# A change to a kernel

A Trainium2 kernel in Tile. Each change is traced through the code before it is run; then its result is given, and at the end why.

## The inputs

From the reference program:

~~~python
D_MODEL = 1024
BATCH = 1
SEQ = 1024
DEPTH = 1
CHUNK = 64
HEAD_SIZE = 64
D_RWKV = D_MODEL
N_RWKV_HEADS = D_RWKV // HEAD_SIZE
D_CONV = D_MODEL
CONV_WIDTH = 31
D_DECAY_LORA = 64
D_AAA_LORA = 64
D_GATE_LORA = 128
D_FF = 4 * D_MODEL
N_BRANCHES = 2
RMS_EPS = 1e-6
LN_EPS = 1e-5
GN_EPS = 64e-5
DECAY_OFFSET = 0.5
COL_RKV = 3 * D_RWKV
COL_GLU = 2 * D_CONV
COL_GATE = N_BRANCHES * D_MODEL
IN_COLS = COL_RKV + COL_GLU + COL_GATE
kernel_name = "hybrid_rwkv7_conformer_gated_block"
_drawn_inputs = setup_inputs
def setup_inputs(seed: int = 0) -> dict:
    key = jax.random.key(seed)
    ks = iter(jax.random.split(key, 40))
    L = DEPTH
    f32 = jnp.float32
    def nrm(shape, scale):
        return jax.random.normal(next(ks), shape, f32) * scale
    def unif(shape, lo, hi):
        return jax.random.uniform(next(ks), shape, f32, minval=lo, maxval=hi)
    return {
        "x": nrm((BATCH, SEQ, D_MODEL), 1.0),
        "norm_mix_g": 1.0 + nrm((L, D_MODEL), 0.05),
        "w_in": nrm((L, D_MODEL, IN_COLS), D_MODEL ** -0.5),
        "b_gate": nrm((L, COL_GATE), 0.1),
        "mu_rkv": unif((L, COL_RKV), 0.0, 1.0),
        "mu_lora": unif((L, 3, D_MODEL), 0.0, 1.0),
        "decay_w0": unif((L, D_RWKV), -3.0, 2.0),
        "decay_w1": nrm((L, D_MODEL, D_DECAY_LORA), D_MODEL ** -0.5),
        "decay_w2": nrm((L, D_DECAY_LORA, D_RWKV), 0.1),
        "aaa_a0": nrm((L, D_RWKV), 0.1),
        "aaa_a1": nrm((L, D_MODEL, D_AAA_LORA), D_MODEL ** -0.5),
        "aaa_a2": nrm((L, D_AAA_LORA, D_RWKV), 0.5 * D_AAA_LORA ** -0.5),
        "gate_g1": nrm((L, D_MODEL, D_GATE_LORA), D_MODEL ** -0.5),
        "gate_g2": nrm((L, D_GATE_LORA, D_RWKV), D_GATE_LORA ** -0.5),
        "k_k": 0.85 + nrm((L, D_RWKV), 0.05),
        "k_a": 1.0 + nrm((L, D_RWKV), 0.05),
        "r_k": nrm((L, N_RWKV_HEADS, HEAD_SIZE), 0.1),
        "ln_x_g": 1.0 + nrm((L, D_RWKV), 0.05),
        "ln_x_b": nrm((L, D_RWKV), 0.02),
        "w_rwkv_proj": nrm((L, D_RWKV, D_MODEL), D_RWKV ** -0.5),
        "conv_w": nrm((L, CONV_WIDTH, D_CONV), CONV_WIDTH ** -0.5),
        "conv_b": nrm((L, D_CONV), 0.02),
        "conv_ln_g": 1.0 + nrm((L, D_CONV), 0.05),
        "conv_ln_b": nrm((L, D_CONV), 0.02),
        "w_conv_proj": nrm((L, D_CONV, D_MODEL), D_CONV ** -0.5),
        "w_out": nrm((L, D_MODEL, D_MODEL), D_MODEL ** -0.5),
        "norm_ff_g": 1.0 + nrm((L, D_MODEL), 0.05),
        "w_ff1": nrm((L, D_MODEL, D_FF), D_MODEL ** -0.5),
        "w_ff2": nrm((L, D_FF, D_MODEL), 0.5 * D_FF ** -0.5),
        "norm_final_g": 1.0 + nrm((D_MODEL,), 0.05),
    }
def setup_inputs(seed=0):
    import zlib
    import numpy as np
    out = dict(_drawn_inputs(seed))
    spreads = {}
    factors = {'b_gate': 3.61,
     'aaa_a0': 4.065,
     'k_k': 46.693,
     'k_a': 3.643,
     'ln_x_g': 4.235,
     'ln_x_b': 8.0,
     'conv_b': 4.549,
     'conv_ln_g': 3.055,
     'conv_ln_b': 8.0,
     'norm_ff_g': 3.24}
    for name, (base, spread) in spreads.items():
        noise = np.random.default_rng([zlib.crc32(name.encode()), seed]).standard_normal(out[name].shape)
        drawn = base * np.exp(spread * noise) if base else spread * noise
        out[name] = __import__('jax').numpy.asarray(drawn.astype(out[name].dtype))
    for name, factor in factors.items():
        out[name] = (out[name] * factor).astype(out[name].dtype)
    return out
~~~

## The kernel

This version passes the check below. Parts that the changes do not touch are left out, as marked.

~~~python
import math
from contextlib import ExitStack
import numpy as np
import concourse.bass as bass
import concourse.tile as tile
from concourse import mybir
from concourse._compat import with_exitstack
F32 = mybir.dt.float32
F32R = mybir.dt.float32r
AF = mybir.ActivationFunctionType
ALU = mybir.AluOpType
PSUM = bass.MemoryType.PSUM
DRAM = bass.MemoryType.DRAM
P = 128
T = 1024
NK = 8
SEG = 512
NSEG = 2
NCH = 8
CW = 31
TICK = 1850.0
GAP = 2000.0
DSHARE = 0.95
NT = 24
W_LB = 2
W_XZ = 2
N_SUB = 2
TRACE = True
KAPPA = math.exp(-0.5)
LN2 = math.log(2.0)
RMS_EPS = 1e-6
LN_EPS = 1e-5
GN_EPS = 64e-5
VEC_NAMES = [
# ... lines 35 to 37 left out
VOFF = {n: 8 * i for i, n in enumerate(VEC_NAMES)}
NVEC = 8 * len(VEC_NAMES)
C_GM = 0
C_SM = C_GM + 128
C_M16 = C_SM + SEG
C_ID = C_M16 + 64
C_ON = C_ID + 128
NCONST = C_ON + 128
C_BO = NCONST
def make_consts():
    c = np.zeros((P, NCONST + 128), np.float32)
    r = np.arange(P)[:, None]
    s = r % 64
    t = np.arange(64)[None, :]
    c[:, C_GM : C_GM + 64] = s < t
    c[:, C_GM + 64 : C_GM + 128] = s <= t
    c[:, C_SM : C_SM + SEG] = (np.arange(SEG) % 64 != 0)[None, :]
    c[:, C_M16 : C_M16 + 64] = (s // 32 == t // 32) & (t // 16 == s // 16 + 1)
    j = np.arange(P)[None, :]
    c[:, C_ID : C_ID + P] = r == j
    c[:, C_BO : C_BO + P] = r // 64 == j // 64
# ... lines 59 to 61 left out
def tile_hybrid_block(ctx: ExitStack, tc: tile.TileContext, xT, win, wap, wcp, wop, wf1, wf2,
                      vec, convw, wa1, g1, w2a2, g2, consts, eye16, out, dbg=None):
    nc = tc.nc
    sync = nc.sync
    class Ordered:
        def __init__(self, engine, price, on):
            self.engine = engine
            self.price = price
            self.on = on
            self.last = None
            self.work = 0.0
        def __getattr__(self, name):
            f = getattr(self.engine, name)
            def issue(*a, **k):
                ins = f(*a, **k)
                self.work += self.price(*a, **k)
                if self.on:
                    if self.last is not None:
                        tc.add_manual_dep(ins.ins, self.last.name, mybir.DependencyInfo(
                            mybir.DependencyClass.NoSync, mybir.DependencyReason.DATA), reason="order")
                    self.last = ins.ins
                else:
                    self.last = None
                return ins
            return issue
    def width(ap):
        return math.prod(ap.shape[1:])
    def mm_price(o, l, r, **k):
        n = width(r) / 2.4
        if r.dtype == F32:
            n *= 2 if l.shape[0] <= 64 and width(l) <= 64 else 4
        return n
    def ew_price(*a, **k):
        return 60 + width(k["out"] if "out" in k else a[0]) / 0.96
    pe = Ordered(nc.tensor, mm_price, True)
    dve = Ordered(nc.vector, ew_price, False)
    act = Ordered(nc.scalar, ew_price, False)
    pool = Ordered(nc.gpsimd, ew_price, False)
    cp = ctx.enter_context(tc.tile_pool(name="cp", bufs=1))
    big = ctx.enter_context(tc.tile_pool(name="big", bufs=2))
    wp = ctx.enter_context(tc.tile_pool(name="wp", bufs=2))
    gp = ctx.enter_context(tc.tile_pool(name="gp", bufs=3, space=PSUM))
    lp = ctx.enter_context(tc.tile_pool(name="lp", bufs=1, space=PSUM))
    mp = ctx.enter_context(tc.tile_pool(name="mp", bufs=2, space=PSUM))
    chp = ctx.enter_context(tc.tile_pool(name="chp", bufs=1, space=PSUM))
    op = ctx.enter_context(tc.tile_pool(name="op", bufs=1, space=PSUM))
    dr = ctx.enter_context(tc.tile_pool(name="dr", bufs=1, space=DRAM))
    def dtile(name, shape):
        return dr.tile(shape, F32, tag=name, name=name)
# ... lines 111 to 116 left out
    al_d = [dtile(f"al_d{i}", [P, T]) for i in range(NK)]
    bn_d = [dtile(f"bn_d{i}", [P, T]) for i in range(NK)]
    tg_d = dtile("tg_d", [P, T])
    NSCR = 2
# ... lines 121 to 123 left out
    cst = cp.tile([P, NCONST], F32, tag="cst", name="cst")
    vt = cp.tile([P, NVEC], F32, tag="vt", name="vt")
    cw = cp.tile([P, NK, CW], F32, tag="cw", name="cw")
    nps = ExitStack()
    np_ = nps.enter_context(tc.tile_pool(name="np", bufs=1))
    xt = np_.tile([P, NK, T], F32, tag="xt", name="xt")
    for kt in range(NK):
        sync.dma_start(xt[:, kt, 0:SEG], xT[kt * P : (kt + 1) * P, 0:SEG])
    sync.dma_start(cst, consts[:, 0:NCONST])
    bones = np_.tile([P, P], F32, tag="bones", name="bones")
    sync.dma_start(bones, consts[:, C_BO : C_BO + P])
    sync.dma_start(vt, vec)
    for kt in range(NK):
# ... lines 137 to 143 left out
    bias = cp.tile([P, 2], F32, tag="bias", name="bias")
    pool.memset(bias[:, 0:1], GN_EPS)
    pool.memset(bias[:, 1:2], math.log(256.0))
    bonr = cp.tile([P, P], F32R, tag="bonr", name="bonr")
    act.activation(bonr, bones, AF.Copy)
    def v(n, i):
        return vt[:, VOFF[n] + i : VOFF[n] + i + 1]
    drv = {}
    def derive(name, src, n, s1, s2):
        t = cp.tile([P, n], F32, tag=name, name=name)
        dve.tensor_scalar(out=t, in0=vt[:, VOFF[src] : VOFF[src] + n], scalar1=s1, scalar2=s2,
                          op0=ALU.mult, op1=ALU.add)
        drv[name] = t
# ... lines 157 to 164 left out
    derive("hclb", "clb", 8, 0.5, 0.0)
    dve.tensor_scalar(out=cw, in0=cw, scalar1=0.5, scalar2=None, op0=ALU.mult)
    derive("ncb", "cb", 8, -1.0, 0.0)
    cws = cp.tile([P, NK, 16], F32, tag="cws", name="cws")
# ... lines 169 to 171 left out
    def dv(n, i):
        return drv[n][:, i : i + 1]
    def gev(name):
        return wp.tile([P, SEG], F32, tag="gev", name=name)
    nload = [0]
    def load_weight(src):
        raw = wp.tile([P, 4, P], F32, tag="raw", name="raw")
        sync.dma_start(raw, src)
        def halve():
            hi = wp.tile([P, 4, P], F32R, tag="whi", name="whi")
            lo = wp.tile([P, 4, P], F32R, tag="wlo", name="wlo")
            act.activation(hi, raw, AF.Copy)
            eng = pool if nload[0] % 2 else dve
            nload[0] += 1
            eng.tensor_tensor(out=lo, in0=raw, in1=hi.bitcast(F32), op=ALU.subtract)
            return hi, lo
        return halve
    def split(hi, lo, src, eng=None):
        act.activation(hi, src, AF.Copy)
        (eng or dve).tensor_tensor(out=lo, in0=src, in1=hi.bitcast(F32), op=ALU.subtract)
    WAIT = "wait"
    def stream(pick):
        after = []
        def halves():
            while True:
                u = pick()
                if u is None:
                    return
                if u is WAIT:
                    yield WAIT, None, None
                elif callable(u):
                    yield u, None, None
                else:
                    for kh in range(2):
                        yield u, kh, load_weight(u[0][:, 4 * kh : 4 * kh + 4, :])
        def follow():
            todo = after[:]
            after.clear()
            for f in todo:
                g = f()
                if g is not None:
                    after.append(g)
        ahead = halves()
        q = []
        def fetch():
            while len(q) < 2 and not (q and q[-1][0] is WAIT):
                e = next(ahead, None)
                if e is None:
                    return
                q.append(list(e) + [None])
        def halve_next():
            if q and q[0][1] is not None and q[0][3] is None:
                q[0][3] = q[0][2]()
        fetch()
        while True:
# ... lines 227 to 244 left out
            if kh == 0:
                ps = {s: gp.tile([P, SEG], F32, tag="g", name="g") for s in segs}
# ... lines 247 to 263 left out
    def run(units):
        todo = list(units)
        for _ in stream(lambda: todo.pop(0) if todo else None):
            pass
    def gemm(wsrc, rhs, evac, segs=(0, 1)):
        run([(wsrc, rhs, evac, segs)])
    def wview(w, m):
        return w[m].rearrange("p (k c) -> p k c", c=P)
    def rms_scale(acc, eps):
        ps = lp.tile([P, SEG], F32, tag="l", name="l")
        pe.matmul(ps, ones, acc, start=True, stop=True)
        rs = acc
        dve.tensor_scalar(out=rs, in0=ps, scalar1=eps, scalar2=None, op0=ALU.add)
        act.activation(rs, rs, AF.Ln)
        act.activation(rs, rs, AF.Exp, scale=-0.5)
        return rs
    TP = T + 2
    hhi = big.tile([P, NK, TP], F32R, tag="big", name="hhi")
    hlo = big.tile([P, NK, TP], F32R, tag="big", name="hlo")
    with nps:
        zc = np_.tile([P, NK, 2], F32, tag="zc", name="zc")
        zd = np_.tile([P, 520], F32, tag="zd", name="zd")
# ... lines 286 to 289 left out
        for s in range(NSEG):
            sl = slice(s * SEG, (s + 1) * SEG)
            acc = np_.tile([P, SEG], F32, tag="acc", name="acc", bufs=2)
            for kt in range(NK):
                sq = np_.tile([P, SEG], F32, tag="sq", name="sq", bufs=3)
# ... lines 295 to 300 left out
            for kt in range(NK):
                h = np_.tile([P, SEG], F32, tag="h", name="h", bufs=3)
# ... lines 303 to 308 left out
    def hrhs(kt, s):
        a = 1 + s * SEG
        return hhi[:, kt, a : a + SEG], hlo[:, kt, a : a + SEG]
    H0, H1 = slice(0, 64), slice(64, 128)
    with ExitStack() as st:
        sp = st.enter_context(tc.tile_pool(name="sp", bufs=1))
        tp = st.enter_context(tc.tile_pool(name="tp", bufs=5))
        rp = st.enter_context(tc.tile_pool(name="rp", bufs=3))
        qp = st.enter_context(tc.tile_pool(name="qp", bufs=4))
        def t2k(name):
            return tp.tile([P, SEG], F32, tag="t2k", name=name)
        def lps():
            return lp.tile([P, SEG], F32, tag="l", name="l")
        def ch(ap):
            return ap.rearrange("p (c t) -> p c t", t=64)
        def lora1(wsrc, mus, ncols, evac):
            ps = [gp.tile([P, SEG], F32, tag="g", name="g") for _ in range(NSEG)]
            for kh in range(2):
                raw = wp.tile([P, 4, P], F32, tag="raw", name="raw")
                sync.dma_start(raw, wsrc[:, 4 * kh : 4 * kh + 4, :])
                for cur in (True, False):
# ... lines 330 to 337 left out
                    whi = wp.tile([P, 4, P], F32R, tag="whi", name="whi")
                    wlo = wp.tile([P, 4, P], F32R, tag="wlo", name="wlo")
# ... lines 340 to 353 left out
        def zt(tag, name, dt=F32R):
            return [qp.tile([P, SEG], dt, tag=tag, name=f"{name}{i}") for i in range(NSEG)]
        def decay_and_a():
# ... lines 357 to 359 left out
            for tgt, src, hi, lo in ((sw, w2a2[0:64], H0, H1), (sa, w2a2[64:128], H1, H0)):
                for i in range(NSEG):
                    cs = slice(i * SEG, (i + 1) * SEG)
                    raw = qp.tile([P, SEG], F32, tag="pl", name="zraw")
                    sync.dma_start(raw[H0], src[:, cs])
                    sync.dma_start(raw[H1], src[:, cs])
                    full = qp.tile([P, SEG], F32R, tag="mr", name="zfull")
# ... lines 367 to 369 left out
            def ev(s, ps):
                act.activation(xw[s][H0], ps[H0], AF.Tanh)
                act.activation(xw[s][H1], ps[H1], AF.Copy)
                for r1, own, other in ((r1w, H0, H1), (r1a, H1, H0)):
                    act.activation(r1[s][own], xw[s][own], AF.Copy)
                    act.activation(r1[s][other], xw[s][own], AF.Copy)
                    dve.tensor_tensor(out=r2[s][own], in0=xw[s][own], in1=r1[s].bitcast(F32)[own],
                                      op=ALU.subtract)
            yield from lora1(wa1, [(0, 0), (1, 64)], 64, ev)
            ZA.append((sw, sa, r1w, r1a, r2))
        ZA = []
        def second_layer(_):
            sw, sa, r1w, r1a, r2 = ZA[0]
            for p in range(NK):
                i, cs = p // 4, slice((p % 4) * P, (p % 4 + 1) * P)
                for s in range(NSEG):
                    sl = slice(s * SEG, (s + 1) * SEG)
                    pss = []
                    for wt_, r1, own in ((sw, r1w, H0), (sa, r1a, H1)):
                        ps = mp.tile([P, SEG], F32, tag="m", name="za")
                        pe.matmul(ps, wt_[i][:, cs], r1[s], start=True, stop=False)
                        pe.matmul(ps, wt_[i][own, cs], r2[s][own], start=False, stop=True)
                        pss.append(ps)
                    yield
                    for ps, nm, dst in zip(pss, ("hw0", "ha0"), (z_d, al_d)):
                        t = qp.tile([P, SEG], F32, tag="pr", name="za")
                        act.activation(t, ps, AF.Tanh, bias=dv(nm, p), scale=0.5)
                        if dst is z_d:
                            dve.tensor_scalar(out=t, in0=t, scalar1=0.5, scalar2=0.5, op0=ALU.mult, op1=ALU.add)
                        sync.dma_start(dst[p][:, sl], t)
        def gate_lora():
            def ev(s, ps):
                t = gev("xg")
                act.activation(t, ps, AF.Tanh, scale=0.5)
                dve.tensor_scalar(out=t, in0=t, scalar1=0.5, scalar2=0.5, op0=ALU.mult, op1=ALU.add)
                sync.dma_start(tg_d[:, s * SEG : (s + 1) * SEG], t)
            yield from lora1(g1, [(2, 0)], 128, ev)
        RKV = {}
        def u_rkv(p, which):
            base = "rkv".index(which)
            last = sp.tile([P, 1], F32, tag="last", name="last", bufs=2)
            def evac(s, ps):
                sh = sp.tile([P, SEG + 1], F32, tag="sh", name="sh")
                if s == 0:
                    dve.memset(sh[:, 0:1], 0.0)
                else:
                    dve.tensor_copy(sh[:, 0:1], last)
                act.activation(sh[:, 1 : SEG + 1], ps, AF.Copy, scale=v("mur", 8 * base + p))
                def rest():
                    t = rp.tile([P, SEG], F32, tag=which, name=which)
                    dve.scalar_tensor_tensor(out=t, in0=ps, scalar=dv("omu", 8 * base + p),
                                             in1=sh[:, 0:SEG], op0=ALU.mult, op1=ALU.add)
                    if s == 0:
                        dve.tensor_copy(last, sh[:, SEG : SEG + 1])
                    RKV[which, NSEG * p + s] = t
                return lambda: rest
            return (wview(win, 8 * base + p), hrhs, evac, (0, 1))
        D = {}
        def parts(src):
            hi = sp.tile([P, SEG], F32R, tag="hsh", name="hsh")
            act.activation(hi, src, AF.Copy)
            lo = sp.tile([P, SEG], F32R, tag="hsl", name="hsl")
            return src, hi, lo
        def parts_lo(src, hi, lo):
            pool.tensor_tensor(out=lo, in0=src, in1=hi.bitcast(F32), op=ALU.subtract)
        def headsum(src, hi, lo):
            ps = lps()
            pe.matmul(ps, bonr, hi, start=True, stop=False)
            pe.matmul(ps, bonr, lo, start=False, stop=True)
            return ps
        def prep(i):
            p, s = divmod(i, NSEG)
            sl = slice(s * SEG, (s + 1) * SEG)
            need("k", i)
            E = D[i] = {"q": [{}, {}]}
# ... lines 445 to 447 left out
            sync.dma_start(ta, al_d[p][:, sl])
            sq = t2k("sq")
            act.activation(sq, k, AF.Square, scale=v("kk", p))
            yield
            hs = parts(sq)
            wt = sp.tile([P, NCH, 65], F32, tag="wt", name="wt")
            pool.memset(wt[:, :, 0:1], 1.0)
            yield
            parts_lo(*hs)
# ... lines 457 to 465 left out
            yield
            rn = sq
            dve.tensor_scalar(out=rn, in0=ps, scalar1=1e-24, scalar2=65536.0, op0=ALU.max, op1=ALU.mult)
            wc = E["wc"] = sp.tile([P, NCH, 1], F32, tag="wc", name="wc", bufs=3)
            pool.tensor_copy(wc, wt[:, :, 64:65])
            yield
            act.activation(rn, rn, AF.Ln)
# ... lines 473 to 482 left out
            bk = E["bk"] = sp.tile([P, NCH, 2, 64], F32, tag="bk", name="bk")
# ... lines 484 to 488 left out
            dve.tensor_tensor(out=k2, in0=k, in1=ta, op=ALU.mult)
            done.add(("k", i))
            rkk = t2k("rkk")
            dve.scalar_tensor_tensor(out=rkk, in0=r, scalar=v("rk", p), in1=k2, op0=ALU.mult, op1=ALU.mult)
# ... lines 493 to 495 left out
            def probe(q):
                qs = slice(4 * q, 4 * q + 4)
                pr = E["q"][q]["pr"] = qp.tile([P, 4, 2, 64], F32, tag="pr", name="pr")
                dve.tensor_tensor(out=pr[:, :, 0, :], in0=ch(kk)[:, qs, :], in1=wt[:, qs, 0:64], op=ALU.mult)
                dve.tensor_tensor(out=pr[:, :, 1, :], in0=ch(r)[:, qs, :], in1=wt[:, qs, 1:65], op=ALU.mult)
# ... lines 501 to 508 left out
            need("v", i)
            bn = rkk
            dve.tensor_tensor(out=bn, in0=ps, in1=RKV["v", i], op=ALU.mult)
            yield
            sync.dma_start(bn_d[p][:, sl], bn)
        def v_tm(i):
            vv = RKV["v", i]
            pv = mp.tile([P, 4, P], F32, tag="m", name="pv")
            for w in range(4):
                pe.transpose(pv[:, w, :], vv[:, w * P : (w + 1) * P], ident)
            done.add(("v", i))
            yield
            for q in range(2):
                sav = qp.tile([P, 4, P], F32, tag="sav", name="sav")
                stv = qp.tile([P, 2, 4, 64], F32, tag="stv", name="stv")
# ... lines 524 to 530 left out
                D[i]["q"][q].update(sav=sav, stv=stv)
                if i % NSEG == 0 and q == 0:
                    pool.memset(stv[0:64, 0, 0, :], 0.0)
                    pool.memset(stv[64:128, 1, 0, :], 0.0)
                yield
        def front(i, q):
            E = D[i]
            bk, Q = E["bk"], E["q"][q]
            if q == 1:
                E["probe"](1)
                done.add(("r", i))
            pt = mp.tile([P, 4, P], F32, tag="m", name="pt")
            for j in range(4):
# ... lines 544 to 546 left out
            bkt = Q["bkt"] = qp.tile([P, 4, P], F32, tag="bkt", name="bkt")
            act.activation(bkt, pt, AF.Copy)
            pl = Q["pl"] = qp.tile([P, 2, 4, 64], F32, tag="pl", name="pl")
            act.activation(pl[0:64, 0], pr[0:64, :, 0, :], AF.Copy)
            act.activation(pl[64:128, 1], pr[64:128, :, 0, :], AF.Copy)
            if q == 0:
                E["lt"] = sp.tile([P, NCH, 64], F32, tag="lt", name="lt")
            lt = E["lt"]
            if q == 1:
                yield
            mr = Q["mr"] = qp.tile([P, 2, 4, 64], F32, tag="mr", name="mr")
            qs = slice(4 * q, 4 * q + 4)
            def mk(a, rows):
                return gm[rows, a : a + 1, :].to_broadcast([rows.stop - rows.start, 4, 64])
            for h in range(2):
                rows = slice(64 * h, 64 * h + 64)
                pg = mp.tile([P, 4, P], F32, tag="m", name="pg")
# ... lines 564 to 566 left out
                yield
                act.activation(lt[rows, qs, :], pg[H0, :, 0:64], AF.Copy)
                dst = pl[H1, 0] if h == 0 else pl[H0, 1]
                dve.tensor_tensor(out=dst, in0=pg[H1, :, 0:64], in1=mk(0, H1), op=ALU.mult)
                dve.tensor_tensor(out=mr[:, h], in0=pg[:, :, 64:128], in1=mk(1, slice(0, 128)), op=ALU.mult)
        def front0(i):
            yield from front(i, 0)
        def front1(i):
            yield from front(i, 1)
        def invert(i):
            E = D[i]
            lt = E["lt"]
            sl_, sx, sz = scr_l[i % NSCR], scr_x[i % NSCR], scr_z[i % NSCR]
            def mat(d, h):
                return d.rearrange("(c h r) -> h c r", h=2, r=4160)[h][:, 0:4096].rearrange(
                    "c (s t) -> s c t", t=64)
            def blk(d):
                return d.rearrange("(q r) -> q r", r=1040)[:, 0:1024].rearrange(
                    "q (s t) -> q s t", t=64)[:, :, 0:16]
            xb = sp.tile([64, 16, 16], F32, tag="xb", name="xb")
            sync.dma_start(xb, eye16)
            for h in range(2):
                sync.dma_start(mat(sl_, h), lt[64 * h : 64 * h + 64])
            lm = sp.tile([P, NCH, 64], F32, tag="lm", name="lm")
            yield
            dve.tensor_tensor(out=lm, in0=lt, in1=m16.unsqueeze(1).to_broadcast([P, NCH, 64]), op=ALU.mult)
            lb = sp.tile([64, 16, 16], F32, tag="lb", name="lb")
            sync.dma_start(lb, blk(sl_))
            for _ in range(W_LB):
                yield
            tmp = sp.tile([64, 16, 16], F32, tag="tmpb", name="tmpb")
            for j in range(15):
                nr, ncol = 15 - j, j + 1
                lcol = lb[:, j, j + 1 : 16].unsqueeze(2).to_broadcast([64, nr, ncol])
                xrow = xb[:, j : j + 1, 0:ncol].to_broadcast([64, nr, ncol])
                pool.tensor_tensor(out=tmp[:, 0:nr, 0:ncol], in0=lcol, in1=xrow, op=ALU.mult)
                pool.tensor_tensor(out=xb[:, j + 1 : 16, 0:ncol], in0=xb[:, j + 1 : 16, 0:ncol],
                                   in1=tmp[:, 0:nr, 0:ncol], op=ALU.add)
                if j % N_SUB == N_SUB - 1:
                    yield
            zb = lb
            pool.tensor_copy(zb, xb.rearrange("q a b -> q b a"))
            sync.dma_start(blk(sx), xb)
            yield
            sync.dma_start(blk(sz), zb)
            xz = sp.tile([P, 2, NCH, 64], F32, tag="xz", name="xz")
# ... lines 613 to 624 left out
            px = mp.tile([P, NCH, 32], F32, tag="m", name="px")
            for c in range(NCH):
                for r in TOPS:
                    pe.matmul(px[r, c, :], z0[r, c, 0:32], t1[r, c, 0:32], start=True, stop=True)
# ... lines 629 to 632 left out
            z2 = E["z"] = sp.tile([P, NCH, 64], F32, tag="z2", name="z2", bufs=2)
            dve.tensor_tensor(out=z2, in0=z0, in1=pz, op=ALU.add)
            yield
            pt = mp.tile([P, NCH, 32], F32, tag="m", name="pt2")
            for c in range(NCH):
                for r, b in zip(TOPS, BOTS):
                    pe.matmul(pt[b, c, :], lt[r, c, 32:64], x0[r, c, 0:32], start=True, stop=True)
            t2 = t1[:, :, 0:32]
            for b in BOTS:
                act.activation(t2[b], pt[b], AF.Copy)
            yield
            pz2 = mp.tile([P, NCH, 32], F32, tag="m", name="pz2")
            for c in range(NCH):
                for r, b in zip(TOPS, BOTS):
                    pe.matmul(pz2[r, c, :], t2[b, c, :], z2[b, c, 32:64], start=True, stop=True)
            for r in TOPS:
                act.activation(z2[r, :, 32:64], pz2[r], AF.Copy)
        TOPS = [slice(64 * h, 64 * h + 32) for h in range(2)]
        BOTS = [slice(64 * h + 32, 64 * h + 64) for h in range(2)]
        def mm64(lhs, rhs):
            ps = mp.tile([P, NCH, 64], F32, tag="m", name="pi")
            for c in range(NCH):
                for h in range(2):
                    rows = slice(64 * h, 64 * h + 64)
                    pe.matmul(ps[rows, c, :], lhs[rows, c, :], rhs[rows, c, :], start=True, stop=True)
            return ps
        def chain(i):
            p, s = divmod(i, NSEG)
            E = D[i]
            z, wc = E["z"], E["wc"]
            hr = [H0, H1]
            po = op.tile([P, NCH, 64], F32, tag="o", name="po")
            for c in range(NCH):
                q, j = divmod(c, 4)
                Q = E["q"][q]
                pc = chp.tile([P, 3, 64], F32, tag="c", name="pc")
                ps1, ps2, ps3 = pc[:, 0], pc[:, 1], pc[:, 2]
                for h in range(2):
                    pe.matmul(ps1[hr[h]], Q["pl"][:, h, j, :], Q["stv"][:, h, j, :], start=True, stop=True)
                rs = sp.tile([P, 64], F32, tag="rsb", name="rsb", bufs=2)
                act.activation(rs, ps1, AF.Copy)
                for h in range(2):
                    pe.matmul(po[hr[h], c, :], Q["stv"][hr[h], h, j, :], Q["pr"][hr[h], j, 1, :],
                              start=True, stop=False)
                last = s == NSEG - 1 and c == NCH - 1
                if not last:
                    stw = sp.tile([P, 64], F32, tag="stw", name="stw", bufs=2)
                    for h in range(2):
                        act.activation(stw[hr[h]], Q["stv"][hr[h], h, j, :], AF.Copy,
                                       scale=wc[hr[h], c, 0:1])
                yield
                for h in range(2):
                    pe.matmul(ps2[hr[h]], z[hr[h], c, :], rs[hr[h]], start=True, stop=True)
                dve.tensor_copy(Q["sav"][0:64, j, 0:64], ps2[0:64])
                act.activation(Q["sav"][0:64, j, 64:128], ps2[64:128], AF.Copy)
                yield
                if not last:
                    for h in range(2):
                        pe.matmul(ps3[hr[h]], Q["bkt"][:, j, 64 * h : 64 * h + 64],
                                  Q["sav"][:, j, 64 * h : 64 * h + 64], start=True, stop=True)
                    if c < NCH - 1:
                        nq, nj = divmod(c + 1, 4)
                        nstv = E["q"][nq]["stv"]
                    else:
                        nj, nstv = 0, D[i + 1]["q"][0]["stv"]
                    for h in range(2):
                        dve.scalar_tensor_tensor(out=nstv[hr[h], h, nj, :], in0=ps3[hr[h]],
                                                 scalar=wc[hr[h], c, 0:1], in1=stw[hr[h]],
                                                 op0=ALU.mult, op1=ALU.add)
                for h in range(2):
                    pe.matmul(po[hr[h], c, :], Q["sav"][:, j, 64 * h : 64 * h + 64], Q["mr"][:, h, j, :],
                              start=False, stop=True)
                if c == NCH - 1:
                    o = E["o"] = sp.tile([P, SEG], F32, tag="gno", name="o")
                    act.activation(o, po.rearrange("p c t -> p (c t)"), AF.Copy)
                yield
        def group_norm(i):
            p, s = divmod(i, NSEG)
            sl = slice(s * SEG, (s + 1) * SEG)
            o = D[i]["o"]
            bn = sp.tile([P, SEG], F32, tag="gnb", name="gnb")
            sync.dma_start(bn, bn_d[p][:, sl])
            hs = parts(o)
            yield
            parts_lo(*hs)
            yield
            ps = headsum(*hs)
            yield
            dve.scalar_tensor_tensor(out=o, in0=ps, scalar=-1.0 / 64, in1=o, op0=ALU.mult, op1=ALU.add)
            yield
            sq = sp.tile([P, SEG], F32, tag="gns", name="gsq")
            act.activation(sq, o, AF.Square)
            yield
            hs = parts(sq)
            yield
            parts_lo(*hs)
            yield
            ps = headsum(*hs)
            yield
            act.activation(sq, ps, AF.Ln, scale=1.0 / 64, bias=bias[:, 0:1])
            yield
            act.activation(sq, sq, AF.Exp, scale=-0.5)
            yield
            dve.tensor_tensor(out=o, in0=o, in1=sq, op=ALU.mult)
            dve.scalar_tensor_tensor(out=o, in0=o, scalar=v("lxg", p), in1=bn, op0=ALU.mult, op1=ALU.add)
            yield
            sync.dma_start(a_d[p][:, sl], o)
        convs = []
        def glu_units(p):
            U = {}
            def ev_b(s, ps):
                U[s] = gev("thb")
                act.activation(U[s], ps, AF.Tanh, scale=0.5)
            def ev_a(s, ps):
                if s == 0:
                    while convs:
                        conv_ops(1, dve.work + TICK)
                    U["u"] = sp.tile([P, 2, 16 + SEG], F32, tag="u", name="u")
                    pool.memset(U["u"][:, :, 0:16], 0.0)
                a = 16 + s * SEG // 2
                dve.scalar_tensor_tensor(
                    out=U["u"][:, :, a : a + SEG // 2].rearrange("p a n -> p n a"),
                    in0=U[s].rearrange("p (n a) -> p n a", a=2), scalar=1.0,
                    in1=ps.rearrange("p (n a) -> p n a", a=2), op0=ALU.add, op1=ALU.mult)
                if s == NSEG - 1:
                    convs.append(conv(p, U["u"]))
            return [(wview(win, 32 + p), hrhs, ev_b, (0, 1)), (wview(win, 24 + p), hrhs, ev_a, (0, 1))]
        def conv(p, u):
            x0, x1 = u[:, 0], u[:, 1]
            def tap(x, a, start=0):
                return x[:, 16 - a : 16 - a + SEG]
            fa = sp.tile([P, SEG], F32, tag="fa", name="fa")
            fb = sp.tile([P, 1 + SEG], F32, tag="fb", name="fb")
            xs = sp.tile([P, 16 + SEG], F32, tag="xs", name="xs")
            pool.memset(fb[:, 0:1], 0.0)
            act.activation(fa, tap(x0, 0), AF.Copy, scale=cw[:, p, 30:31])
            act.activation(fb[:, 1:], tap(x1, 0), AF.Copy, scale=cw[:, p, 29:30])
            yield
            dve.tensor_tensor(out=xs, in0=x0, in1=x1, op=ALU.add)
            yield
            for a in range(1, 16):
                for f, x, w in ((fa, x0, 30 - 2 * a), (fb[:, 1:], x1, 29 - 2 * a)):
                    if w >= 0:
                        dve.scalar_tensor_tensor(out=f, in0=tap(x, a), scalar=cw[:, p, w : w + 1], in1=f,
                                                 op0=ALU.mult, op1=ALU.add)
                        yield
            y = u.rearrange("p a n -> p (a n)")[:, 0:T]
            ye = y.rearrange("p (n a) -> p a n", a=2)
            dve.scalar_tensor_tensor(out=ye[:, 0], in0=fa, scalar=v("cb", p), in1=fb[:, 0:SEG],
                                     op0=ALU.add, op1=ALU.add)
            yield
            dve.scalar_tensor_tensor(out=fa, in0=fa, scalar=dv("ncb", p), in1=fb[:, 1:],
                                     op0=ALU.add, op1=ALU.add)
            yield
            done.add(("conv", p))
            for a in range(16):
                dve.scalar_tensor_tensor(out=ye[:, 1] if a == 15 else fa, in0=tap(xs, a),
                                         scalar=cws[:, p, 15 - a : 16 - a], in1=fa,
                                         op0=ALU.mult, op1=ALU.subtract if a == 0 else ALU.add)
                yield
            sync.dma_start(c_d[p], y)
        def gate_unit(n):
            m, gi = n % NK, n // NK
            gd = (ga_d, gc_d)[gi]
            def evac(s, ps):
                t = gev("gt")
                act.activation(t, ps, AF.Tanh, scale=0.5, bias=dv("hbg", 8 * gi + m))
                sync.dma_start(gd[m][:, s * SEG : (s + 1) * SEG], t)
            return (wview(win, 40 + n), hrhs, evac, (0, 1))
        done = set()
        def passed(*names):
            return lambda: all(i < 0 or (n, i) in done for n, i in names)
        todo = [(passed(), [u_rkv(0, "k"), decay_and_a, u_rkv(0, "r"), u_rkv(0, "v"), gate_lora])]
        for p in range(NK):
            if p:
                i = NSEG * p + NSEG - 1 - 3
                todo += [(passed((n, i)), [u_rkv(p, n)]) for n in "krv"]
        todo += [(lambda p=p: p == 0 or ("conv", p - 1) in done, glu_units(p)) for p in range(NK)]
        todo += [(passed(), [gate_unit(n)]) for n in range(2 * NK)]
        now = []
        def pick():
            if not now:
                n = next((j for j, (ready, _) in enumerate(todo) if ready()), None)
                if n is None:
                    return WAIT if todo else None
                now.extend(todo.pop(n)[1])
            return now.pop(0)
        G = stream(pick)
        def large(until):
            while pe.work < until:
                e = next(G, None)
                if not e:
                    return e is not None
            return True
        def need(which, i):
            while (which, i) not in RKV:
                if TRACE: print("need", which, i)
                if not next(G):
                    raise RuntimeError((which, i))
        def conv_ops(n, until):
            while convs and n > 0 and dve.work < until:
                n -= 1
                if next(convs[0], "end") == "end":
                    convs.pop(0)
        NI = NK * NSEG
        PLAN = [(7, 2, prep), (20, 2, front0), (24, 2, front1), (29, 2, v_tm), (28, 2, invert), (29, 0, group_norm)]
        PLAN = [(t % NT, d - t // NT, f) for t, d, f in PLAN]
        while not ZA:
            next(G)
        for e in (dve, act, pool):
            e.on = True
        pe0 = pe.work
        behind = 0
        n = 0
        for i in range(-2, NI + 1):
            if i == -2:
                live = [second_layer(0)]
            for t in range(NT):
                if i == NI and t > 18:
                    continue
                n += 1
                d0 = dve.work
                if t == 0 and 0 <= i < NI:
                    live.insert(0, chain(i))
                live = [g for g in live if next(g, "end") != "end"]
                for t0, d, f in PLAN:
                    if t0 == t and 0 <= i + d < NI:
                        g = f(i + d)
                        next(g)
                        live.append(g)
                if TRACE and pe.work > pe0 + n * TICK: print("tick over", i, t, pe.work - pe0 - n * TICK)
                large(pe0 + n * TICK)
                if i == NI:
                    behind = 0
                conv_ops(2, d0 + TICK * DSHARE - behind)
                behind = max(0, behind + dve.work - d0 - TICK)
            if TRACE: print("step", i, len(todo), len(convs), pe.work-pe0-n*TICK)
        while convs or any(len(u) == 2 for _, u in todo):
            large(pe.work + TICK)
            conv_ops(2, dve.work + TICK)
        for e in (dve, act, pool):
            e.on = False
    lt_ = ctx.enter_context(tc.tile_pool(name="late", bufs=1))
    wk = ctx.enter_context(tc.tile_pool(name="wk", bufs=4))
    def wkt(name):
        return wk.tile([P, SEG], F32, tag="wk", name=name)
    def acts(name):
        return [(lt_.tile([P, T], F32R, tag="act", name=f"{name}h{i}", bufs=16),
                 lt_.tile([P, T], F32R, tag="act", name=f"{name}l{i}", bufs=16)) for i in range(NK)]
    def arhs(tiles):
        def f(kt, s):
            h, l = tiles[kt]
            return h[:, s * SEG : (s + 1) * SEG], l[:, s * SEG : (s + 1) * SEG]
        return f
    tas = ExitStack()
    ta_ = tas.enter_context(tc.tile_pool(name="ta", bufs=1))
    g2t = ta_.tile([P, T], F32, tag="g2t", name="g2t")
    sync.dma_start(g2t, g2)
    tg = ta_.tile([P, T], F32, tag="tg", name="tg")
    sync.dma_start(tg, tg_d)
    A = acts("a")
    for s in range(NSEG):
        for kt in range(NK):
            sl = slice(s * SEG, (s + 1) * SEG)
            large(pe.work + GAP)
            y3 = wkt("y3")
            sync.dma_start(y3, a_d[kt][:, sl])
            ps = lp.tile([P, SEG], F32, tag="l", name="l")
            pe.matmul(ps, g2t[:, kt * P : (kt + 1) * P], tg[:, sl], start=True, stop=True)
            dve.scalar_tensor_tensor(out=y3, in0=y3, scalar=v("lxb", kt), in1=ps, op0=ALU.add, op1=ALU.mult)
            split(A[kt][0][:, sl], A[kt][1][:, sl], y3)
    while large(pe.work + 1):
        pass
    mean = [None, None]
    for s in range(NSEG):
        sl = slice(s * SEG, (s + 1) * SEG)
        acc = lt_.tile([P, SEG], F32, tag="cmean", name="cmean", bufs=2)
        for kt in range(NK):
            c = wkt("cl")
            if kt == 0:
                sync.dma_start(acc, c_d[kt][:, sl])
            else:
                sync.dma_start(c, c_d[kt][:, sl])
                dve.tensor_tensor(out=acc, in0=acc, in1=c, op=ALU.add)
        ps = lp.tile([P, SEG], F32, tag="l", name="l")
        pe.matmul(ps, ones, acc, start=True, stop=True)
        act.activation(acc, ps, AF.Copy)
        mean[s] = acc
    crs = [None, None]
    for s in range(NSEG):
        sl = slice(s * SEG, (s + 1) * SEG)
        acc = lt_.tile([P, SEG], F32, tag="cvar", name="cvar", bufs=2)
        for kt in range(NK):
            c = wkt("cl")
            sync.dma_start(c, c_d[kt][:, sl])
            dve.tensor_tensor(out=c, in0=c, in1=mean[s], op=ALU.subtract)
            if kt == 0:
                act.activation(acc, c, AF.Square)
            else:
                act.activation(c, c, AF.Square)
                dve.tensor_tensor(out=acc, in0=acc, in1=c, op=ALU.add)
        crs[s] = rms_scale(acc, LN_EPS)
    chi = big.tile([P, NK, TP], F32R, tag="big", name="chi")
    clo = big.tile([P, NK, TP], F32R, tag="big", name="clo")
    def ev_pa(m):
        def f(s, ps):
            sl = slice(s * SEG, (s + 1) * SEG)
            g = wkt("ga")
            sync.dma_start(g, ga_d[m][:, sl])
            dve.scalar_tensor_tensor(out=g, in0=g, scalar=1.0, in1=ps, op0=ALU.add, op1=ALU.mult)
            sync.dma_start(y_d[m][:, sl], g)
        return f
    def conv_act(kt, s):
        sl = slice(s * SEG, (s + 1) * SEG)
        c = wkt("cn")
        sync.dma_start(c, c_d[kt][:, sl])
        dve.tensor_tensor(out=c, in0=c, in1=mean[s], op=ALU.subtract)
        dve.tensor_tensor(out=c, in0=c, in1=crs[s], op=ALU.mult)
        th = wkt("cth")
        act.activation(th, c, AF.Tanh, scale=dv("hclg", kt), bias=dv("hclb", kt))
        act.activation(c, c, AF.Identity, scale=v("clg", kt), bias=v("clb", kt))
        dve.scalar_tensor_tensor(out=c, in0=th, scalar=1.0, in1=c, op0=ALU.add, op1=ALU.mult)
        split(chi[:, kt, sl], clo[:, kt, sl], c, pool)
    for m in range(NK):
        gemm(wview(wap, m), arhs(A), ev_pa(m))
        conv_act(m, 0)
        conv_act(m, 1)
    Y = acts("y")
    def ev_pc(m):
        def f(s, ps):
            sl = slice(s * SEG, (s + 1) * SEG)
            g = wkt("gc")
            sync.dma_start(g, gc_d[m][:, sl])
            ya = wkt("ya")
            sync.dma_start(ya, y_d[m][:, sl])
            dve.scalar_tensor_tensor(out=g, in0=g, scalar=1.0, in1=ps, op0=ALU.add, op1=ALU.mult)
            dve.scalar_tensor_tensor(out=g, in0=g, scalar=0.5, in1=ya, op0=ALU.mult, op1=ALU.add)
            split(Y[m][0][:, sl], Y[m][1][:, sl], g)
        return f
    def crhs(kt, s):
        return chi[:, kt, s * SEG : (s + 1) * SEG], clo[:, kt, s * SEG : (s + 1) * SEG]
# ... lines 974 to 976 left out
    xp = ctx.enter_context(tc.tile_pool(name="xp", bufs=1))
    x1 = [xp.tile([P, T], F32, tag=f"x1_{m}", name=f"x1_{m}") for m in range(NK)]
    nacc = [lt_.tile([P, SEG], F32, tag="cvar", name=f"nacc{s}", bufs=2) for s in range(NSEG)]
    def add_square(s, m, acc, src):
        if m == 0:
            act.activation(acc, src, AF.Square)
        else:
            t = wkt("sq")
            act.activation(t, src, AF.Square)
            dve.tensor_tensor(out=acc, in0=acc, in1=t, op=ALU.add)
    def ev_x1(m):
        def f(s, ps):
            sl = slice(s * SEG, (s + 1) * SEG)
            t = wkt("xr")
            sync.dma_start(t, xT[m * P : (m + 1) * P, sl])
            dve.scalar_tensor_tensor(out=x1[m][:, sl], in0=ps, scalar=0.5, in1=t, op0=ALU.mult, op1=ALU.add)
            add_square(s, m, nacc[s], x1[m][:, sl])
        return f
    h2h = big.tile([P, NK, TP], F32R, tag="big", name="h2h")
    h2l = big.tile([P, NK, TP], F32R, tag="big", name="h2l")
    for s in range(NSEG):
        for m in range(NK):
            gemm(wview(wop, m), arhs(Y), ev_x1(m), segs=(s,))
        rs = rms_scale(nacc[s], RMS_EPS)
        sl = slice(s * SEG, (s + 1) * SEG)
        for kt in range(NK):
            t = wkt("h2")
            dve.scalar_tensor_tensor(out=t, in0=x1[kt][:, sl], scalar=v("nff", kt), in1=rs,
                                     op0=ALU.mult, op1=ALU.mult)
            split(h2h[:, kt, sl], h2l[:, kt, sl], t, dve if kt % 2 else pool)
    def h2rhs(kt, s):
        return h2h[:, kt, s * SEG : (s + 1) * SEG], h2l[:, kt, s * SEG : (s + 1) * SEG]
    NG = 4
    for g in range(NG):
        Fh = acts(f"f{g}_")
        def ev_f(i):
            def f(s, ps):
                sl = slice(s * SEG, (s + 1) * SEG)
                t = wkt("fr")
                act.activation(t, ps, AF.Relu)
                act.activation(t, t, AF.Square)
                split(Fh[i][0][:, sl], Fh[i][1][:, sl], t)
            return f
        for i in range(NK):
            gemm(wview(wf1, 8 * g + i), h2rhs, ev_f(i))
        lastg = g == NG - 1
        fa = [lt_.tile([P, SEG], F32, tag="cmean", name=f"fa{s}", bufs=2) for s in range(NSEG)] if lastg else None
        def ev_2(m):
            def f(s, ps):
                sl = slice(s * SEG, (s + 1) * SEG)
                dve.tensor_tensor(out=x1[m][:, sl], in0=x1[m][:, sl], in1=ps, op=ALU.add)
                if lastg:
                    add_square(s, m, fa[s], x1[m][:, sl])
            return f
        if not lastg:
            for m in range(NK):
                gemm(wview(wf2, 8 * g + m), arhs(Fh), ev_2(m))
        else:
            for s in range(NSEG):
                for m in range(NK):
                    gemm(wview(wf2, 8 * g + m), arhs(Fh), ev_2(m), segs=(s,))
                rs = rms_scale(fa[s], RMS_EPS)
                sl = slice(s * SEG, (s + 1) * SEG)
                for m in range(NK):
                    t = wkt("ot")
                    dve.scalar_tensor_tensor(out=t, in0=x1[m][:, sl], scalar=v("nfin", m), in1=rs,
                                             op0=ALU.mult, op1=ALU.mult)
# ... lines 1044 to 1049 left out
    def wl(w):
        k, m = w.shape
        return c(w.reshape(k // 1024, 8, P, m // P, P).transpose(0, 3, 2, 1, 4)).reshape(-1, P, 1024)
    def cols(a):
        return np.asarray(a).reshape(-1, P).T
    def kw(w):
        return w.reshape(8, P, w.shape[1]).transpose(1, 0, 2)
    def a(z):
        return np.asarray(z)
# ... lines 1059 to 1074 left out
def kernel(**inputs):
    import concourse.bacc as bacc
    from concourse.bass_utils import run_bass_kernel_spmd
    arrays = host_arrays(**inputs)
    nc = bacc.Bacc("TRN2", target_bir_lowering=False, num_devices=1)
    args = [nc.dram_tensor(n, z.shape, mybir.dt.from_np(z.dtype), kind="ExternalInput").ap()
            for n, z in arrays.items()]
    args.append(nc.dram_tensor("outT", (1024, 1024), F32, kind="ExternalOutput").ap())
    with tile.TileContext(nc) as tc:
        tile_hybrid_block(tc, *args)
    r = run_bass_kernel_spmd(nc, [arrays], core_ids=[0])
    return np.ascontiguousarray(r.results[0]["outT"].T).reshape(1, 1024, 1024)
~~~

## The check

Each version is built for the chip and then run in the instruction-level simulator with its race detector on. The run must end, and the outputs must be finite and agree with the reference within bounds. A version can fail by a data race, a semaphore race, a deadlock, NaN or inf, wrong values, a read of memory that it has not written, or a refusal by the build. The simulator fills memory that was never written with NaN and refuses most reads of bytes that still belong to an earlier tile. Tile gives a tile its slot at its first write; tiles of one tag take their slots in the order in which the code first writes them, while other ready work may be reordered; a deadlock over slots is found when the kernel is built.

## Change 1, to the kernel above

~~~diff
--- before.py
+++ after.py
@@ -18,7 +18,7 @@
 NSEG = 2
 NCH = 8
 CW = 31
-TICK = 1850.0
+TICK = 1800.0
 GAP = 2000.0
 DSHARE = 0.95
 NT = 24
@@ -550,7 +550,7 @@
             act.activation(pl[0:64, 0], pr[0:64, :, 0, :], AF.Copy)
             act.activation(pl[64:128, 1], pr[64:128, :, 0, :], AF.Copy)
             if q == 0:
-                E["lt"] = sp.tile([P, NCH, 64], F32, tag="lt", name="lt")
+                E["lt"] = sp.tile([P, NCH, 64], F32, tag="lt", name="lt", bufs=2)
             lt = E["lt"]
             if q == 1:
                 yield
@@ -710,8 +710,6 @@
             p, s = divmod(i, NSEG)
             sl = slice(s * SEG, (s + 1) * SEG)
             o = D[i]["o"]
-            bn = sp.tile([P, SEG], F32, tag="gnb", name="gnb")
-            sync.dma_start(bn, bn_d[p][:, sl])
             hs = parts(o)
             yield
             parts_lo(*hs)
@@ -733,7 +731,14 @@
             yield
             act.activation(sq, sq, AF.Exp, scale=-0.5)
             yield
+            yield
             dve.tensor_tensor(out=o, in0=o, in1=sq, op=ALU.mult)
+            yield
+            bn = sp.tile([P, SEG], F32, tag="gns", name="gnb")
+            sync.dma_start(bn, bn_d[p][:, sl])
+            yield
+            yield
+            yield
             dve.scalar_tensor_tensor(out=o, in0=o, scalar=v("lxg", p), in1=bn, op0=ALU.mult, op1=ALU.add)
             yield
             sync.dma_start(a_d[p][:, sl], o)
@@ -771,6 +776,8 @@
             dve.tensor_tensor(out=xs, in0=x0, in1=x1, op=ALU.add)
             yield
             for a in range(1, 16):
+                if a == 8:
+                    done.add(("conv", p))
                 for f, x, w in ((fa, x0, 30 - 2 * a), (fb[:, 1:], x1, 29 - 2 * a)):
                     if w >= 0:
                         dve.scalar_tensor_tensor(out=f, in0=tap(x, a), scalar=cw[:, p, w : w + 1], in1=f,
@@ -784,7 +791,6 @@
             dve.scalar_tensor_tensor(out=fa, in0=fa, scalar=dv("ncb", p), in1=fb[:, 1:],
                                      op0=ALU.add, op1=ALU.add)
             yield
-            done.add(("conv", p))
             for a in range(16):
                 dve.scalar_tensor_tensor(out=ye[:, 1] if a == 15 else fa, in0=tap(xs, a),
                                          scalar=cws[:, p, 15 - a : 16 - a], in1=fa,
@@ -835,8 +841,8 @@
                 if next(convs[0], "end") == "end":
                     convs.pop(0)
         NI = NK * NSEG
-        PLAN = [(7, 2, prep), (20, 2, front0), (24, 2, front1), (29, 2, v_tm), (28, 2, invert), (29, 0, group_norm)]
-        PLAN = [(t % NT, d - t // NT, f) for t, d, f in PLAN]
+        PLAN = [(2, 2, prep), (24, 0, group_norm), (15, 2, front0), (24, 2, front1), (34, 2, v_tm), (28, 2, invert)]
+        PLAN = [(t % NT, d - t // NT, n, f) for n, (t, d, f) in enumerate(PLAN)]
         while not ZA:
             next(G)
         for e in (dve, act, pool):
@@ -846,20 +852,17 @@
         n = 0
         for i in range(-2, NI + 1):
             if i == -2:
-                live = [second_layer(0)]
+                live = [(len(PLAN), second_layer(0))]
             for t in range(NT):
-                if i == NI and t > 18:
+                if i == NI and t > 20:
                     continue
                 n += 1
                 d0 = dve.work
                 if t == 0 and 0 <= i < NI:
-                    live.insert(0, chain(i))
-                live = [g for g in live if next(g, "end") != "end"]
-                for t0, d, f in PLAN:
-                    if t0 == t and 0 <= i + d < NI:
-                        g = f(i + d)
-                        next(g)
-                        live.append(g)
+                    live.append((-1, chain(i)))
+                live += [(rank, f(i + d)) for t0, d, rank, f in PLAN if t0 == t and 0 <= i + d < NI]
+                live.sort(key=lambda g: g[0])
+                live = [g for g in live if next(g[1], "end") != "end"]
                 if TRACE and pe.work > pe0 + n * TICK: print("tick over", i, t, pe.work - pe0 - n * TICK)
                 large(pe0 + n * TICK)
                 if i == NI:
@@ -891,8 +894,8 @@
     tg = ta_.tile([P, T], F32, tag="tg", name="tg")
     sync.dma_start(tg, tg_d)
     A = acts("a")
-    for s in range(NSEG):
-        for kt in range(NK):
+    for kt in range(NK):
+        for s in range(NSEG):
             sl = slice(s * SEG, (s + 1) * SEG)
             large(pe.work + GAP)
             y3 = wkt("y3")
@@ -900,26 +903,28 @@
             ps = lp.tile([P, SEG], F32, tag="l", name="l")
             pe.matmul(ps, g2t[:, kt * P : (kt + 1) * P], tg[:, sl], start=True, stop=True)
             dve.scalar_tensor_tensor(out=y3, in0=y3, scalar=v("lxb", kt), in1=ps, op0=ALU.add, op1=ALU.mult)
-            split(A[kt][0][:, sl], A[kt][1][:, sl], y3)
+            split(A[kt][0][:, sl], A[kt][1][:, sl], y3, pool if kt % 2 else dve)
     while large(pe.work + 1):
         pass
     mean = [None, None]
-    for s in range(NSEG):
+    crs = [None, None]
+    def conv_mean(s):
         sl = slice(s * SEG, (s + 1) * SEG)
         acc = lt_.tile([P, SEG], F32, tag="cmean", name="cmean", bufs=2)
         for kt in range(NK):
-            c = wkt("cl")
             if kt == 0:
                 sync.dma_start(acc, c_d[kt][:, sl])
             else:
+                c = wkt("cl")
                 sync.dma_start(c, c_d[kt][:, sl])
                 dve.tensor_tensor(out=acc, in0=acc, in1=c, op=ALU.add)
+        yield
         ps = lp.tile([P, SEG], F32, tag="l", name="l")
         pe.matmul(ps, ones, acc, start=True, stop=True)
         act.activation(acc, ps, AF.Copy)
         mean[s] = acc
-    crs = [None, None]
-    for s in range(NSEG):
+        yield
+    def conv_var(s):
         sl = slice(s * SEG, (s + 1) * SEG)
         acc = lt_.tile([P, SEG], F32, tag="cvar", name="cvar", bufs=2)
         for kt in range(NK):
@@ -931,7 +936,9 @@
             else:
                 act.activation(c, c, AF.Square)
                 dve.tensor_tensor(out=acc, in0=acc, in1=c, op=ALU.add)
+        yield
         crs[s] = rms_scale(acc, LN_EPS)
+        yield
     chi = big.tile([P, NK, TP], F32R, tag="big", name="chi")
     clo = big.tile([P, NK, TP], F32R, tag="big", name="clo")
     def ev_pa(m):
@@ -953,10 +960,21 @@
         act.activation(c, c, AF.Identity, scale=v("clg", kt), bias=v("clb", kt))
         dve.scalar_tensor_tensor(out=c, in0=th, scalar=1.0, in1=c, op0=ALU.add, op1=ALU.mult)
         split(chi[:, kt, sl], clo[:, kt, sl], c, pool)
+    def conv_branch():
+        for f in (conv_mean, conv_var):
+            for _ in zip(f(0), f(1)):
+                yield
+        for kt in range(NK):
+            for s in range(NSEG):
+                conv_act(kt, s)
+            if kt % 2:
+                yield
+    background = conv_branch()
     for m in range(NK):
+        next(background, None)
         gemm(wview(wap, m), arhs(A), ev_pa(m))
-        conv_act(m, 0)
-        conv_act(m, 1)
+    for _ in background:
+        pass
     Y = acts("y")
     def ev_pc(m):
         def f(s, ps):
~~~

### Trace

1. The hunks, in order.
 - `TICK` 1850 → 1800: pacing of `large` and `conv_ops`.
 - Tag `lt` in `sp` gets `bufs=2`.
 - `group_norm`: `bn` leaves tag `gnb` for `gns` and loads later; five yields added.
 - `conv`: `done.add(("conv", p))` moves to `a == 8`.
 - `PLAN`: prep at 2, group_norm at 24, front0 at 15, front1 at 24, v_tm at 34, invert at 28; each entry gets a rank.
 - Tick loop: `live` holds (rank, generator), sorted each tick; `second_layer` has rank `len(PLAN)`; the last step runs to t = 20.
 - Late part: `A` loop order swapped, odd `kt` split on `pool`, conv mean and variance become generators driven by `conv_branch` between gemms.

2. `lt` and `gnb` space. `[P, 8, 64]` F32 is 2048 bytes per partition, so `lt` adds 2048. The vanished tag `gnb`, `[P, 512]` F32, gives back 2048. `gns` keeps its shape. The net is 0 bytes.

3. Does `bn` in `gns` overwrite `sq`? Its first write is the DMA after `dve.tensor_tensor(out=o, in0=o, in1=sq, op=ALU.mult)`, the last reader of `sq`. Slot release depends on all accessors, so the load waits for that multiply. `bn_d` was stored in `prep`, two steps earlier. The next `gsq` comes a step later, after the reader of `bn`. Closed.

4. Group norm timing. 24 gives t = 0, d = -1. Its segments run t = 0 to 16: parts 0, headsum 2, second parts 5, headsum 7, Ln 8, Exp 9, multiply 11, load 12, final op 15, store 16. `chain(i)` writes `E["o"]` at its 24th segment, t = 23, so `D[i]["o"]` exists at t = 0 of the next step. In step NI the limit t ≤ 20 covers 16. Closed.

5. `prep` and `group_norm` share `hsh`, `hsl` and the single slot of `lp`. Both starts moved by 5 (7 → 2 and 29 → 24), so their offset stays 2: group norm's headsum at 2, prep's `parts(sq)` at 3. Prep's later segments are partly left out, so its second headsum cannot be placed. No finding rests on it.

6. `done` for conv at `a == 8`: could unit p+1 overwrite `u` early? `ev_a` runs `while convs: conv_ops(1, dve.work + TICK)` before it makes the new `u`, so the whole old conv is emitted first. The flag only lets the gemm start sooner. Closed by that loop.

7. v_tm at 34 is t = 10, d = 1. `u_rkv(p, "v")` needs `("v", 2p-2)`, set at step 2p-3, t = 10. `prep(2p)`, which asks for v, starts at step 2p-2, t = 2. The flag comes first. The chain reads `stv` of item i from step i on, after step i-1 t = 10. Closed.

8. The start-up step i = -2. `live = [(len(PLAN), second_layer(0))]`, rank 6. `second_layer` yields once per (p, s), 16 times, after the matmuls of the pair. Trip t = 0: matmuls of group 0. Trip t = 1: evacuation of group 0, matmuls of group 1. Trip t = 15: evacuation of group 14, matmuls of group 15. Trip t = 16: evacuation of group 15, end.
 `prep(0)` reads `al_d[0]` at t = 2; the store of p = 0, s = 0 was emitted at t = 1. That holds.

9. What else runs in step -2? `front0` is (15, 2), so t = 15, d = 2 and i + d = 0: `front0(0)` starts at t = 15. Before the change it started at t = 20, after `second_layer` had ended at 16. Now they overlap for t = 15 and 16. Question: in which order, and over which buffers?
 The order comes from `live.sort(key=lambda g: g[0])`: front0 has rank 2, `second_layer` rank 6. At t = 15 the first segment of `front0(0)` is emitted before evacuation 14.

10. The buffers: `mp` has `bufs=2`, and all its tiles have tag `m`. Each group of `second_layer` makes two tiles, `ps = mp.tile([P, SEG], F32, tag="m", name="za")`, fills both with matmuls, then yields. At the end of t = 14 the two slots hold the two `za` tiles of group 14. Their reader, `act.activation(t, ps, AF.Tanh, bias=dv(nm, p), scale=0.5)`, is not yet emitted. Other `mp` users (`v_tm`, `invert`, front1) start in step -1, and prep's visible PSUM use is `lps()`, so the slots are these two.

11. First segment of `front0(0)`: `pt = mp.tile([P, 4, P], F32, tag="m", name="pt")`, a third tile of the tag. Its writers are in left-out lines, but `act.activation(bkt, pt, AF.Copy)` reads it in the same segment, before any yield (for q == 0 the `if q == 1: yield` is skipped). So some write of `pt` must precede this copy. That write needs a slot, so one `za` tile of group 14 must be released, and so its Tanh must have run.

12. Could the Tanh be moved ahead of the copy? `act` is `Ordered`, and `for e in (dve, act, pool): e.on = True` precedes the tick loop. Each act instruction therefore gets `tc.add_manual_dep(ins.ins, self.last.name, ...)` on the previous one. The copy into `bkt` is emitted at the start of t = 15 and the Tanh of group 14 later in that tick, so the Tanh depends on the copy.
 The cycle: write of `pt` → slot of `za` 14 → Tanh of group 14 → act order → copy of `pt` to `bkt` → write of `pt`. Releasing only one of the two `za` tiles does not help, as both Tanhs come after the copy.

13. Could `za` 14 have had an earlier evacuation? The evacuation loop stands directly after the `yield`, and the generator is resumed only once per tick, in sorted order. Nothing else advances it. `large` drives `G`, a separate stream. The cycle depends on no timing, and `TICK` does not enter.

14. The old order for comparison: at t = 16 of step -2 `second_layer` evacuated group 15 and ended, and `front0(0)` asked for `pt` at t = 20 with both slots free of pending readers. The shift by 5 and the ranking remove that separation.

15. Later steps: from t = 15 of step i at the earliest, `pl` and `bkt` of (i+2, 0) take slots last read by chunk 3, at t = 9 and t = 11 of the chain. These are in order. Prep's `probe(0)` takes the `pr` slot read by chunk 3 at t = 9, but its segment is left out.

16. The late part. `mean[s]` is set in `conv_mean`, and both generators of `zip(f(0), f(1))` are advanced past that assignment before `conv_var` starts. `zip` stops when `f(0)` ends; by then `f(1)` has run its second segment, so `mean[1]` and `crs[1]` are set. `for _ in background: pass` finishes `conv_act` before `crhs` is used. The `pool` operands in `split` are SBUF tiles, and the Trainium skill bars GpSimd only from PSUM. No fault here.

17. Weighing. The circular wait of steps 10 to 12 follows from the printed loops, two slots and the fixed act order. It is met in the first step, on every schedule, and slot deadlocks are found at build. The unplaced prep segments are secondary. The forecast is a deadlock over the `mp` slots at step -2, t = 15.

Verdict before the run: it deadlocks (chance of passing: 6 in 100).

### Result

The version passed the check.

## Why change 1 passed

A near version deadlocked:

~~~text
DeadlockException: Deadlock detected!
Tile lt_1485 (needed by I-1498, InstActivation from kernel.py::76) is waiting for a slot of tag 'lt' (without tag= or offset=, a tile's tag is its name) of pool 'sp' (bufs=1); all of that tag's slots are held by lt_1028.
Tile pi_1516 (needed by I-1517, InstMatmult from kernel.py::76) is waiting for a slot of tag 'm' of pool 'mp' (bufs=2); all of that tag's slots are held by pg_1487, pg_1501.
Tile raw_1652 (needed by I-1653, InstDMACopy from kernel.py::179) is waiting for a slot of tag 'raw' (without tag= or offset=, a tile's tag is its name) of pool 'wp' (bufs=2); all of that tag's slots are held by raw_1446, raw_1559.
[cut]
~~~

From that version to this one:

~~~diff
--- before.py
+++ after.py
@@ -19,5 +19,5 @@
 NCH = 8
 CW = 31
-TICK = 1850.0
+TICK = 1800.0
 GAP = 2000.0
 DSHARE = 0.95
@@ -551,5 +551,5 @@
             act.activation(pl[64:128, 1], pr[64:128, :, 0, :], AF.Copy)
             if q == 0:
-                E["lt"] = sp.tile([P, NCH, 64], F32, tag="lt", name="lt")
+                E["lt"] = sp.tile([P, NCH, 64], F32, tag="lt", name="lt", bufs=2)
             lt = E["lt"]
             if q == 1:
@@ -711,6 +711,4 @@
             sl = slice(s * SEG, (s + 1) * SEG)
             o = D[i]["o"]
-            bn = sp.tile([P, SEG], F32, tag="gnb", name="gnb")
-            sync.dma_start(bn, bn_d[p][:, sl])
             hs = parts(o)
             yield
@@ -733,7 +731,12 @@
             yield
             act.activation(sq, sq, AF.Exp, scale=-0.5)
-            for _ in range(6):
-                yield
+            yield
+            yield
             dve.tensor_tensor(out=o, in0=o, in1=sq, op=ALU.mult)
+            yield
+            bn = sp.tile([P, SEG], F32, tag="gns", name="gnb")
+            sync.dma_start(bn, bn_d[p][:, sl])
+            yield
+            yield
             yield
             dve.scalar_tensor_tensor(out=o, in0=o, scalar=v("lxg", p), in1=bn, op0=ALU.mult, op1=ALU.add)
~~~

The tight place is the life of `lt`. `invert` starts at t = 4 and still reads it in `pe.matmul(pt[b, c, :], lt[r, c, 32:64], ...)`, after the segment at t = 15 that sends `zb`. `front0` of the next item starts at t = 15 and writes its own `lt` in `act.activation(lt[rows, qs, :], pg[H0, :, 0:64], AF.Copy)`. With `bufs=2` that write gets the other slot.

The near version has one slot, and its message shows the waits that make up the cycle. `lt_1485`, needed by an InstActivation, waits for `lt_1028`. `pi_1516`, an `mm64` tile, waits for slots of `m` held by `pg_1487` and `pg_1501`. Those are freed only by their readers in `front`, the copies into `lt` and the `dve` multiplies, and the first copy is that blocked activation; `act` issues in order. The old `lt` is freed only after `invert`'s later matmuls, which on the ordered `pe` come behind the `pi` matmuls. That `pi_1516` belongs to the `invert` reading `lt_1028` is likely; the message does not say so.

The rule, from the message and the stated slot behaviour, is that a first write waits while all of its tag's slots are held by tiles whose accessors have not all finished. With two slots, an `lt` is replaced two items later, after its `invert` has ended.

On a chip. No chip run of this version is shown, and a pass in the simulator leaves that open.

The trace in hindsight. Step 11 went wrong: "reads it in the same segment, before any yield". Left-out lines stand between `pt = mp.tile(...)` and `act.activation(bkt, pt, AF.Copy)`, and the absence of a `yield` there was assumed. The pass means that the claimed order does not hold; likely a `yield` stands there. Then at t = 15 only PE work on `pt` is emitted, the Tanh of group 14 follows on `act` without the `bkt` copy ahead of it, and that copy comes at t = 16, before group 15's evacuation. Steps 12 and 17 fall with step 11, and so does the cycle that step 13 takes for granted; what step 13 says of when `za` 14 is evacuated holds.

What the print did show: the segment is not fully visible, so step 11 could not be closed, and `second_layer`, `front`'s `pg` and `v_tm` all put a yield right after their PE work.

Step 2 treated `bufs=2` on `lt` only as 2048 bytes and never asked which reader of the old `lt` is still pending at t = 15. Step 3 miscounts the age of `bn_d`: `prep` of item i starts in step i-2 and its group norm loads in step i+1, three steps on and not two; its conclusion stands. Group norm's t = 0 to 16 holds.

To carry over. When a software-pipelined stage is moved earlier, compare each of its tiles' first write with the last read of the previous holder of that slot, following the fixed order of every engine on the way. Do not call two instructions one segment when lines between them are not shown.
